# A change to a kernel

A Trainium2 kernel in Tile for eight cores. Each change is traced through the code before it is run; then its result is given, and at the end why.

## The inputs

From the reference program:

~~~python
D_MODEL = 1024
BATCH = 1
SEQ = 512
DEPTH = 1
PLE_DIM = 256
D_FF = 2816
POOL_WIDTH = 512
POOL_WINDOWS = (2, 4, 8, 16)
POOL_GROUPS = len(POOL_WINDOWS)
POOL_GROUP_DIM = POOL_WIDTH // POOL_GROUPS
HEAD_DIM = 64
N_Q_HEADS = 8
N_KV_HEADS = 2
Q_PER_KV = N_Q_HEADS // N_KV_HEADS
ATTN_WIDTH = N_Q_HEADS * HEAD_DIM
KV_WIDTH = N_KV_HEADS * HEAD_DIM
WINDOW = 128
BLOCK = 128
MIX_IN = POOL_WIDTH + ATTN_WIDTH + 2 * KV_WIDTH
MIX_OUT = POOL_WIDTH + ATTN_WIDTH
EPS = 1e-6
NEG_INF = -1e30
kernel_name = "hymba_pool_swa_sink_macaron_ple"
_drawn_inputs = setup_float32
def setup_float32(seed: int = 0) -> dict:
    key = jax.random.key(0)
    ks = jax.random.split(key, 24)
    f32 = jnp.float32
    def w(k, shape, fan_in):
        return jax.random.normal(k, shape, f32) * (fan_in ** -0.5)
    def gain(k, shape):
        return 1.0 + 0.05 * jax.random.normal(k, shape, f32)
    L = DEPTH
    return {
        "x": jax.random.normal(ks[0], (BATCH, SEQ, D_MODEL), f32),
        "p": jax.random.normal(ks[1], (DEPTH, BATCH, SEQ, PLE_DIM), f32),
        "ffn1_norm": gain(ks[2], (L, D_MODEL)),
        "ffn1_w_gate": w(ks[3], (L, D_MODEL, D_FF), D_MODEL),
        "ffn1_w_up": w(ks[4], (L, D_MODEL, D_FF), D_MODEL),
        "ffn1_w_down": w(ks[5], (L, D_FF, D_MODEL), D_FF),
        "mix_norm": gain(ks[6], (L, D_MODEL)),
        "w_in": w(ks[7], (L, D_MODEL, MIX_IN), D_MODEL),
        "pool_w": w(ks[8], (L, POOL_GROUPS, POOL_GROUP_DIM, POOL_GROUP_DIM), POOL_GROUP_DIM),
        "pool_scale": gain(ks[9], (L, POOL_WIDTH)),
        "q_norm": gain(ks[10], (L, HEAD_DIM)),
        "k_norm": gain(ks[11], (L, HEAD_DIM)),
        "attn_sinks": jax.random.normal(ks[12], (L, N_Q_HEADS), f32),
        "pool_out_norm": gain(ks[13], (L, POOL_WIDTH)),
        "attn_out_norm": gain(ks[14], (L, ATTN_WIDTH)),
        "w_out": w(ks[15], (L, MIX_OUT, D_MODEL), MIX_OUT),
        "ffn2_norm": gain(ks[16], (L, D_MODEL)),
        "ffn2_w_gate": w(ks[17], (L, D_MODEL, D_FF), D_MODEL),
        "ffn2_w_up": w(ks[18], (L, D_MODEL, D_FF), D_MODEL),
        "ffn2_w_down": w(ks[19], (L, D_FF, D_MODEL), D_FF),
        "ple_norm": gain(ks[20], (L, D_MODEL)),
        "w_ple_gate": w(ks[21], (L, D_MODEL, D_MODEL), D_MODEL),
        "w_ple_proj": w(ks[22], (L, PLE_DIM, D_MODEL), PLE_DIM),
    }
def setup_float32(seed=0):
    import zlib
    import numpy as np
    out = dict(_drawn_inputs(seed))
    spreads = {}
    factors = {'attn_sinks': 6.033, 'ffn2_norm': 4.132, 'ple_norm': 8.0}
    for name, (base, spread) in spreads.items():
        noise = np.random.default_rng([zlib.crc32(name.encode()), seed]).standard_normal(out[name].shape)
        drawn = base * np.exp(spread * noise) if base else spread * noise
        out[name] = __import__('jax').numpy.asarray(drawn.astype(out[name].dtype))
    for name, factor in factors.items():
        out[name] = (out[name] * factor).astype(out[name].dtype)
    return out
def setup_inputs():
    return {k: jnp.asarray(v).astype(jnp.bfloat16) for k, v in setup_float32(0).items()}
~~~

## The kernel

This version passes the check below.

~~~python
import numpy as np
import ml_dtypes
import concourse.bass as bass
from concourse import mybir
BF = mybir.dt.bfloat16
F32 = mybir.dt.float32
I32 = mybir.dt.int32
ALU = mybir.AluOpType
ACT = mybir.ActivationFunctionType
AX = mybir.AxisListType
G8 = [list(range(8))]
EPS = 1e-6
MAGIC = 1594953885.75
RS_A = 2.25330494
RS_B = 2.28251861
WINDOWS = (2, 4, 8, 16)
def input_shard_spec():
    c8 = ("core_a", "core_b", "hbm")
    return {
        "ffn1_w_gate": (None, None, c8),
        "ffn1_w_up": (None, None, c8),
        "ffn1_w_down": (None, c8, None),
        "ffn2_w_gate": (None, None, c8),
        "ffn2_w_up": (None, None, c8),
        "ffn2_w_down": (None, c8, None),
    }
def _tables():
    sel = np.zeros((128, 2, 32), np.float32)
    for p in range(128):
        for m in range(2):
            sel[p, m, 16 * m + p % 16] = 0.25
    blk = np.zeros((128, 128), np.float32)
    blk[:64, :64] = 1 / 64
    blk[64:, 64:] = 1 / 64
    rep = np.zeros((128, 128), np.float32)
    for j in range(4):
        rep[j, 32 * j:32 * j + 32] = 1.0
    cst = np.concatenate([np.eye(128, dtype=np.float32), blk, sel.reshape(128, 64), rep], axis=1)
    quad = np.zeros((128, 128), np.float32)
    for p in range(128):
        quad[p, p % 32::32] = 1.0 / 1024
    r = np.arange(32)[:, None]
    kk = np.arange(160)[None, :]
    band = (kk > r) & (kk <= r + 128)
    masks = np.zeros((9, 128, 160), np.float32)
    cnt = np.zeros((9, 128, 128), np.float32)
    for c in range(9):
        ok = band & (kk >= (128 - 32 * c if c < 8 else 0))
        masks[c] = np.tile(np.where(ok, 0.0, -1e30), (4, 1))
        for g, w in enumerate(WINDOWS):
            pos = np.arange(32) + (32 * c if c < 8 else 256)
            cnt[c, :, 32 * g:32 * g + 32] = 1.0 / np.minimum(pos + 1, w)
    return cst.astype(ml_dtypes.bfloat16), quad, masks.astype(ml_dtypes.bfloat16), cnt
def kernel(tc, ins, outs):
    nc = tc.nc
    out = outs[0]
    cst_np, quad_np, masks_np, cnt_np = _tables()
    cst_d = nc.inline_tensor(cst_np, "cst_tab")
    quad_d = nc.inline_tensor(quad_np, "quad_tab")
    mask_d = nc.inline_tensor(masks_np, "mask_tab")
    cnt_d = nc.inline_tensor(cnt_np, "cnt_tab")
    with (
        tc.manual_schedule(engines={mybir.EngineType.PE, mybir.EngineType.Pool, mybir.EngineType.SP}),
        tc.sbuf_pool(name="w", bufs=1) as wp,
        tc.sbuf_pool(name="a", bufs=2) as ap,
        tc.psum_pool(name="pgu", bufs=3) as pgu,
        tc.psum_pool(name="px", bufs=1) as pxp,
        tc.psum_pool(name="pm", bufs=2) as pm,
    ):
        V, S, T, SP, G = nc.vector, nc.scalar, nc.tensor, nc.sync, nc.gpsimd
        def wt(shape, dt, name):
            return wp.tile(shape, dt, name=name)
        def bank(ch, shape, dt=F32):
            return pm.tile(shape, dt, name=f"m{ch}", tag=f"m{ch}")
        x = ins["x"]
        xt = {}
        xv = [x[0, ch * 256:(ch + 1) * 256, :].rearrange("(s m r) d -> m s r d", m=2, r=16) for ch in range(2)]
        xtt = [wt([128, 2, 1024], BF, f"xt{ch}") for ch in range(2)]
        for ch in range(2):
            for m in range(2):
                xt[ch, m] = xtt[ch][:, m, :]
        w1g = wt([128, 8, 352], BF, "w1g")
        w1u = wt([128, 8, 352], BF, "w1u")
        w2g = wt([128, 8, 352], BF, "w2g")
        w2u = wt([128, 8, 352], BF, "w2u")
        w1d = wt([128, 3, 1024], BF, "w1d")
        w2d = wt([128, 3, 1024], BF, "w2d")
        cst = wt([128, 448], BF, "cst")
        ident = cst[:, 0:128]
        blk = cst[:, 128:256]
        sel = cst[:, 256:320].rearrange("p (m r) -> p m r", m=2)
        rep = cst[:, 320:448]
        gr1 = wt([8, 128], BF, "gr1")
        def load_gu(tile, name, k0, k1):
            src = ins[name][0].rearrange("(k p) f -> p k f", p=128)
            SP.dma_start(out=tile[:, k0:k1, :], in_=src[:, k0:k1, :])
        def load_d(tile, name):
            src = ins[name][0]
            SP.dma_start(out=tile[:, 0:2, :], in_=src[0:256].rearrange("(k p) f -> p k f", p=128))
            SP.dma_start(out=tile[0:96, 2, :], in_=src[256:352])
        def rows(ap_, name):
            G.dma_start(out=ap_, in_=ins[name][0].rearrange("(k p) -> k p", p=128))
        SP.dma_start(out=xt[0, 0], in_=xv[0][0])
        S.dma_start(out=xt[0, 1], in_=xv[0][1])
        rows(gr1[:], "ffn1_norm")
        SP.dma_start(out=cst[:], in_=cst_d[:, :])
        load_gu(w1g, "ffn1_w_gate", 0, 2)
        load_gu(w1u, "ffn1_w_up", 0, 2)
        load_gu(w1g, "ffn1_w_gate", 2, 5)
        load_gu(w1u, "ffn1_w_up", 2, 5)
        load_gu(w1g, "ffn1_w_gate", 5, 8)
        load_gu(w1u, "ffn1_w_up", 5, 8)
        for m in range(2):
            SP.dma_start(out=xt[1, m], in_=xv[1][m])
        load_d(w1d, "ffn1_w_down")
        gr = wt([64, 128], BF, "gr")
        xown = wt([64, 1024], BF, "xown")
        onef = wt([1, 128], F32, "onef")
        epsf = wt([1, 32], F32, "epsf")
        sk = wt([128, 2], F32, "sk")
        one1k = wt([128, 128], BF, "one1k")
        one512 = wt([128, 128], BF, "one512")
        H = wt([128, 20, 192], BF, "H")
        V.memset(gr[:], 0.0)
        V.memset(one1k[:], 1.0 / 1024)
        V.memset(one512[:], 1.0 / 512)
        V.memset(onef[:], 1.0)
        V.memset(epsf[:], EPS)
        V.memset(H[:, 0:4, :], 0.0)
        oneb = wt([128, 128], BF, "oneb")
        V.memset(oneb[:], 1.0)
        win = wt([128, 8, 1280], BF, "win")
        wo = wt([128, 8, 1024], BF, "wo")
        wpg = wt([128, 8, 1024], BF, "wpg")
        wpp = xtt[0]
        w_in = ins["w_in"][0].rearrange("(k p) f -> p k f", p=128)
        SP.dma_start(out=win[:, :, 1024:1280], in_=w_in[:, :, 1024:1280])
        SP.dma_start(out=win[:, :, 0:512], in_=w_in[:, :, 0:512])
        pw = wt([128, 4, 128], BF, "pw")
        SP.dma_start(out=pw[:], in_=ins["pool_w"][0].rearrange("g c d -> c g d"))
        pid_v = nc.vector.partition_id()
        early = wt([128, 1], BF, "early")
        V.tensor_copy(early[:], oneb[:, bass.ds(pid_v, 1)])
        snk = wt([4, 2], BF, "snk")
        mkl = wt([128, 2, 160], BF, "mkl")
        icnt = wt([128, 2, 128], F32, "icnt")
        quad = wt([128, 128], F32, "quad")
        pown = wt([64, 256], BF, "pown")
        def pool_loads():
            pid_g = nc.gpsimd.partition_id()
            for ch in range(2):
                G.dma_start(out=xown[32 * ch:32 * ch + 32, :], in_=x[0, bass.ds(pid_g * 32 + 256 * ch, 32), :])
            rows(gr[8:16, :], "mix_norm")
            rows(gr[16:24, :], "ffn2_norm")
            rows(gr[24:32, :], "ple_norm")
            rows(gr[32:36, :], "pool_scale")
            rows(gr[36:40, :], "pool_out_norm")
            G.dma_start(out=gr[40:44, :].rearrange("j (g d) -> j g d", g=2),
                        in_=ins["attn_out_norm"][0].rearrange("(g j d) -> j g d", g=2, j=4))
            for i, name in ((44, "q_norm"), (45, "k_norm")):
                G.dma_start(out=gr[i:i + 1, :].rearrange("o (a d) -> o a d", a=2),
                            in_=ins[name][0:1, :].unsqueeze(1).broadcast_to((1, 2, 64)))
            G.dma_start(out=snk[:], in_=ins["attn_sinks"][0].rearrange("(g j) -> j g", g=2))
            G.dma_start(out=mkl[:, 0, :], in_=mask_d[bass.ds(pid_g, 1), :, :].rearrange("o p f -> (o p) f"))
            G.dma_start(out=mkl[:, 1, :], in_=mask_d[8, :, :])
            G.dma_start(out=icnt[:, 0, :], in_=cnt_d[bass.ds(pid_g, 1), :, :].rearrange("o p f -> (o p) f"))
            G.dma_start(out=icnt[:, 1, :], in_=cnt_d[8, :, :])
            G.dma_start(out=quad[:], in_=quad_d[:, :])
            for ch in range(2):
                G.dma_start(out=pown[32 * ch:32 * ch + 32, :], in_=ins["p"][0, 0, bass.ds(pid_g * 32 + 256 * ch, 32), :])
        def gate(tile, src):
            G.tensor_copy(tile[0:1, 0, 0:1], src)
        def load_wo(i):
            if i == 0:
                SP.dma_start(out=wo[:, 0:4, :], in_=ins["w_out"][0, 0:512, :].rearrange("(k p) n -> p k n", p=128))
            else:
                for g in range(2):
                    SP.dma_start(out=wo[64 * g:64 * g + 64, 4:8, :],
                                 in_=ins["w_out"][0, 512 + 256 * g:768 + 256 * g, :].rearrange("(j d) n -> d j n", j=4))
        gT = wt([128, 48], F32, "gT")
        def gcol(r0, n, w):
            return gT[:, r0:r0 + n].unsqueeze(2).broadcast_to((128, n, w))
        def small_setup():
            ps = pxp.tile([128, 64], BF, name="x", tag="x")
            T.transpose(ps[:], gr[:], ident[0:64, 0:64])
            V.tensor_copy(gT[:, 8:48], ps[:, 8:48])
            V.tensor_scalar(gT[:, 44:45], ps[:, 44:45], 0.125, None, ALU.mult)
            ps = pxp.tile([128, 2], F32, name="x", tag="x")
            T.matmul(ps[:], lhsT=rep[0:4, :], rhs=snk[:], start=True, stop=True)
            V.tensor_copy(sk[:], ps[:])
        def rsq(name, src, shape):
            r = ap.tile(shape, F32, name=name)
            t = ap.tile(shape, F32, name=name + "_t")
            V.tensor_scalar(r[:].bitcast(I32), src.bitcast(I32), -0.5, MAGIC, ALU.mult, ALU.add)
            V.tensor_tensor(t[:], r[:], r[:], ALU.mult)
            V.tensor_tensor(t[:], t[:], src, ALU.mult)
            V.scalar_tensor_tensor(t[:], t[:], -RS_A, t[:], ALU.add, ALU.mult)
            V.scalar_tensor_tensor(r[:], t[:], RS_B, r[:], ALU.add, ALU.mult)
            return r
        h1T = [wt([128, 8, 256], BF, f"h1T{ch}") for ch in range(2)]
        def x_stats(ch):
            ms = wt([128, 2], F32, f"xms{ch}")
            h = [xt[ch, m] for m in range(2)]
            junk = yss[0]
            S.activation(junk[:, 1, :], xt[ch, 1], ACT.Square, scale=1.0 / 32, accum_out=ms[:, 1:2])
            V.scalar_tensor_tensor(junk[:, 0, :], xt[ch, 0], 1.0 / 1024, xt[ch, 0], ALU.mult, ALU.mult, accum_out=ms[:, 0:1])
            V.tensor_scalar(ms[:], ms[:], EPS, None, ALU.add)
            r = rsq("rx", ms[:], [128, 2])
            V.tensor_scalar(h[0], xt[ch, 0], r[:, 0:1], None, ALU.mult)
            if ch == 0:
                S.activation(h[1], xt[ch, 1], ACT.Copy, scale=r[:, 1:2])
            else:
                V.tensor_scalar(h[1], xt[ch, 1], r[:, 1:2], None, ALU.mult)
            return h
        def x_trans(ch, h):
            hT = h1T[ch]
            if ch == 0:
                ps = pxp.tile([128, 8], BF, name="x", tag="x")
                T.transpose(ps[:], gr1[:], ident[0:8, 0:8])
                V.tensor_copy(gT[:, 0:8], ps[:])
            for kb in range(4):
                ps = bank(kb % 2, [128, 2, 256], BF)
                for k2 in range(2):
                    k = kb * 2 + k2
                    for m in range(2):
                        T.transpose(ps[:, k2, 128 * m:128 * m + 128], h[m][:, 128 * k:128 * k + 128], ident)
                k = 2 * kb
                V.tensor_scalar(hT[:, k, :], ps[:, 0, :], gT[:, k:k + 1], None, ALU.mult)
                S.activation(hT[:, k + 1, :], ps[:, 1, :], ACT.Copy, scale=gT[:, k + 1:k + 2])
        MT = ((0, 128), (128, 128), (256, 96))
        def ffn_gu(rhs, wg, wu, aT, k_outer):
            pss = {}
            def mm(mt, k):
                o, sz = MT[mt]
                if k == 0:
                    pss[mt] = pgu.tile([128, 2, 256], F32, name="gu", tag="gu")
                ps = pss[mt]
                T.matmul(ps[:sz, 0, :], lhsT=wg[:, k, o:o + sz], rhs=rhs(k), start=(k == 0), stop=(k == 7), skip_group_check=True)
                T.matmul(ps[:sz, 1, :], lhsT=wu[:, k, o:o + sz], rhs=rhs(k), start=False, stop=(k == 7), skip_group_check=True)
            def act(mt):
                sz = MT[mt][1]
                ps = pss[mt]
                t = ap.tile([128, 256], F32, name="tanh")
                S.activation(t[:sz], ps[:sz, 0, :], ACT.Tanh, scale=0.5)
                V.scalar_tensor_tensor(t[:sz], t[:sz], 1.0, ps[:sz, 0, :], ALU.add, ALU.mult)
                V.tensor_tensor(aT[:sz, mt, :], t[:sz], ps[:sz, 1, :], ALU.mult)
            if k_outer:
                for k in range(5):
                    for mt in range(3):
                        mm(mt, k)
                    yield
                for mt in range(3):
                    for k in range(5, 8):
                        mm(mt, k)
                    act(mt)
                    if mt == 1:
                        yield
                yield
            else:
                for mt in range(3):
                    for k in range(8):
                        mm(mt, k)
                        if k == 1 and mt > 0:
                            act(mt - 1)
                        if k % 2 == 1:
                            yield
                act(2)
        def ffn_down(aT, wd, ys, yr, cc, sem):
            inc = 0
            for m in range(2):
                for h in range(2):
                    ps = pgu.tile([128, 512], F32, name="gu", tag="gu")
                    for mt in range(3):
                        sz = MT[mt][1]
                        T.matmul(ps[:], lhsT=aT[:sz, mt, 128 * m:128 * m + 128], rhs=wd[:sz, mt, 512 * h:512 * h + 512],
                                 start=(mt == 0), stop=(mt == 2))
                    dst = ys[:, m, 512 * h:512 * h + 512]
                    if h == 0:
                        V.tensor_copy(dst, ps[:])
                    else:
                        S.copy(dst, ps[:])
                    if not (m == 1 and h == 1):
                        if h == 1:
                            inc += cc.remote_dma_broadcast_einops(yr[:, m, :], ys[:, m, :], remote_sem=sem,
                                                                  rearrange="R (S r) f -> S (R r) f")
                        yield
            inc += cc.remote_dma_broadcast_einops(yr[:, 1, :], ys[:, 1, :], remote_sem=sem,
                                                  rearrange="R (S r) f -> S (R r) f")
            cc.wait_inc(sem, inc, acquire=[yr[:]])
            yield
        aTs = {}
        yrs = {}
        for ch in range(2):
            aTs[0, ch] = aTs[1, ch] = wt([128, 3, 256], BF, f"aT{ch}")
            for st in range(2):
                yrs[st, ch] = wt([128, 2, 1024], BF, f"yr{st}{ch}")
        yss = [wt([128, 2, 1024], BF, "ys")] * 2
        hdst = [H[:, 4 + 8 * ch:12 + 8 * ch, :] for ch in range(2)]
        hs = [wt([128, 192], BF, f"hs{ch}") for ch in range(2)]
        h2 = [wt([128, 8, 32], BF, f"h2{ch}") for ch in range(2)]
        h2all = [wt([128, 8, 8, 32], BF, f"h2all{ch}") for ch in range(2)]
        x2h = [wt([128, 8, 32], BF, f"x2h{ch}") for ch in range(2)]
        x2l = [wt([128, 8, 32], BF, f"x2l{ch}") for ch in range(2)]
        x1T = wt([128, 8, 2, 32], F32, "x1T")
        mg = wt([128, 8, 2, 32], BF, "mg")
        og_ = h1T
        o_ = [wt([128, 256], BF, f"o{ch}") for ch in range(2)]
        pph = [wt([128, 256], F32, f"pph{ch}") for ch in range(2)]
        def ffn(st, ch, rhs, cc, sem, k_outer=False):
            wg, wu, wd = ((w1g, w1u, w1d), (w2g, w2u, w2d))[st]
            yield from ffn_gu(rhs, wg, wu, aTs[st, ch], k_outer)
            yield from ffn_down(aTs[st, ch], wd, yss[ch], yrs[st, ch], cc, sem)
        def xsum(ps, yr):
            for m in range(2):
                for k in range(8):
                    T.matmul(ps[:, k, 16 * m:16 * m + 16], lhsT=yr[:, m, 128 * k:128 * k + 128], rhs=sel[:, 0, 0:16],
                             start=False, stop=(k == 7 and m == 1), skip_group_check=True)
        def stat(dst, n, sq, one):
            for k in range(n):
                T.matmul(dst, lhsT=one[:], rhs=sq[:, k, :], start=False, stop=False, skip_group_check=True)
            T.matmul(dst, lhsT=onef[0:1, :], rhs=epsf[0:1, :], start=False, stop=True, skip_group_check=True)
        def mid(ch, cc, sem_h):
            yr = yrs[0, ch]
            psx = bank(ch, [128, 9, 32])
            for k in range(8):
                T.matmul(psx[:, k, :], lhsT=xown[:, 128 * k:128 * k + 128], rhs=ident[0:64, 32 * ch:32 * ch + 32],
                         start=(k == 0), stop=False, skip_group_check=True)
            xsum(psx, yr)
            xsq = ap.tile([128, 8, 32], BF, name="xsq")
            S.activation(xsq[:], psx[:, 0:8, :], ACT.Square)
            x1g = ap.tile([128, 8, 32], BF, name="x1g")
            V.tensor_tensor(x1g[:, 0:4, :], psx[:, 0:4, :], gcol(8, 4, 32), ALU.mult)
            V.tensor_tensor(x1g[:, 4:8, :], psx[:, 4:8, :], gcol(12, 4, 32), ALU.mult)
            S.copy(x1T[:, :, ch, :], psx[:, 0:8, :])
            yield
            pss = psx[:, 8, :]
            pk = bank(ch, [128, 7, 32])
            offs = [1024, 1152, 0, 128, 256, 384]
            def proj(t):
                for k in range(8):
                    T.matmul(pk[:, t, :], lhsT=win[:, k, offs[t]:offs[t] + 128], rhs=x1g[:, k, :],
                             start=(t == 0 and k == 0), stop=(k == 7), skip_group_check=True)
            proj(0)
            ksq = ap.tile([128, 32], BF, name="ksq")
            S.activation(ksq[:], pk[:, 0, :], ACT.Square)
            stat(pss, 8, xsq, one1k)
            e1 = ap.tile([128, 32], F32, name="e1")
            V.tensor_scalar(e1[:], pss, EPS, None, ALU.mult)
            e1r = ap.tile([1, 4, 32], F32, name="e1r")
            V.tensor_copy(e1r[:], e1[0:1, :].unsqueeze(1).broadcast_to((1, 4, 32)))
            yield
            proj(1)
            proj(2)
            yield
            T.matmul(pk[:, 6, :], lhsT=blk, rhs=ksq[:], start=False, stop=True, skip_group_check=True)
            rk0 = ap.tile([128, 32], F32, name="rk0")
            V.tensor_tensor(rk0[:], e1[:], pk[:, 6, :], ALU.add)
            rk = rsq("rk", rk0[:], [128, 32])
            R = rsq("R", pss, [128, 32])
            for t in range(3, 6):
                proj(t)
            V.scalar_tensor_tensor(hs[ch][:, 0:32], pk[:, 0, :], gT[:, 45:46], rk[:], ALU.mult, ALU.mult)
            V.tensor_tensor(hs[ch][:, 32:192].rearrange("p (t r) -> p t r", t=5), pk[:, 1:6, :],
                            R[:].unsqueeze(1).broadcast_to((128, 5, 32)), ALU.mult)
            inc = cc.remote_dma_broadcast_einops(hdst[ch], hs[ch][:], remote_sem=sem_h, repeat="R p f -> S p R f")
            cc.wait_inc(sem_h, inc, acquire=[hdst[ch]])
            yield
            pq = bank(ch, [128, 5, 32])
            for k in range(8):
                for j in range(4):
                    for g in range(2):
                        c0 = 512 + 256 * g + 64 * j
                        T.matmul(pq[64 * g:64 * g + 64, j, :], lhsT=win[:, k, c0:c0 + 64], rhs=x1g[:, k, :],
                                 start=(j == 0 and k == 0), stop=(k == 7), tile_position=(0, 64 * g), skip_group_check=True)
                if k == 3:
                    yield
            qsq = ap.tile([128, 4, 32], BF, name="qsq")
            S.activation(qsq[:], pq[:, 0:4, :], ACT.Square)
            qn = ap.tile([128, 4, 32], BF, name="qn")
            V.tensor_scalar(qn[:], pq[:, 0:4, :], gT[:, 44:45], None, ALU.mult)
            yield
            v2 = pq[:, 4, 0:2]
            T.matmul(v2, lhsT=qsq[:].rearrange("p j r -> p (j r)"), rhs=blk[:, 0:128:64], start=False, stop=False,
                     skip_group_check=True)
            T.matmul(v2, lhsT=e1r[:].rearrange("p j r -> p (j r)"), rhs=onef[0:1, 0:2], start=False, stop=True,
                     skip_group_check=True)
            kw = ap.tile([128, 5, 32], BF, name="kw")
            vw = ap.tile([128, 5, 32], BF, name="vw")
            uw = ap.tile([128, 4, 2, 32], BF, name="uw")
            V.tensor_copy(kw[:], H[:, bass.ds(pid_v + 8 * ch, 5), 0:32])
            rq = rsq("rq", v2, [128, 2])
            sv = ap.tile([128, 2], F32, name="sv")
            V.tensor_tensor(sv[:], rq[:], v2, ALU.mult)
            V.tensor_tensor(sv[:], sv[:], sk[:], ALU.mult)
            yield
            V.tensor_copy(vw[:], H[:, bass.ds(pid_v + 8 * ch, 5), 32:64])
            V.tensor_copy(uw[:].rearrange("p g s r -> p s g r"),
                          H[:, bass.ds(pid_v + (8 * ch + 3), 2), 64:192].rearrange("p s (g r) -> p s g r", g=4))
            kwf = kw[:].rearrange("p a b -> p (a b)")
            vwf = vw[:].rearrange("p a b -> p (a b)")
            P = ap.tile([128, 2, 161], BF, name="P")
            nm = ap.tile([128, 2], F32, name="nm")
            ss = ap.tile([128, 2], F32, name="ss")
            for g in range(2):
                psS = bank(ch, [128, 161])
                T.matmul(psS[:, 0:160], lhsT=ident, rhs=mkl[:, ch, :], start=True, stop=False, skip_group_check=True)
                V.tensor_copy(psS[:, 160:161], sv[:, g:g + 1])
                for j in range(4):
                    T.matmul(psS[32 * j:32 * j + 32, 0:160], lhsT=qn[64 * g:64 * g + 64, j, :],
                             rhs=kwf[64 * g:64 * g + 64, :], start=False, stop=True, skip_group_check=True,
                             tile_position=(64 * g, 32 * j))
                V.tensor_reduce(nm[:, g:g + 1], psS[:], AX.X, ALU.max, negate=True)
                V.tensor_tensor(nm[:, g:g + 1], nm[:, g:g + 1], rq[:, g:g + 1], ALU.mult)
                S.activation(P[:, g, :], psS[:], ACT.Exp, bias=nm[:, g:g + 1], scale=rq[:, g:g + 1], accum_out=ss[:, g:g + 1])
                V.reciprocal(ss[:, g:g + 1], ss[:, g:g + 1])
                V.tensor_scalar(P[:, g, 0:160], P[:, g, 0:160], ss[:, g:g + 1], None, ALU.mult)
            yield
            psV = bank(ch, [128, 2, 128], BF)
            for h in range(2):
                T.transpose(psV[0:80, h, :], vwf[:, 80 * h:80 * h + 80], ident)
            vT = ap.tile([128, 2, 128], BF, name="vT")
            S.copy(vT[0:80], psV[0:80])
            pp, yv, ysq = pool_branch(ch, uw)
            yield
            psT = bank(ch, [128, 4, 128], BF)
            pT = ap.tile([128, 4, 128], BF, name="pT")
            for g in range(2):
                for h in range(2):
                    T.transpose(psT[0:80, 2 * g + h, :], P[:, g, 80 * h:80 * h + 80], ident)
                V.tensor_copy(pT[0:80, 2 * g:2 * g + 2], psT[0:80, 2 * g:2 * g + 2])
            pool_norm(ch, pp, yv, ysq)
            yield
            po = bank(ch, [128, 4, 32])
            for g in range(2):
                for h in range(2):
                    T.matmul(po[64 * g:64 * g + 64], lhsT=vT[0:80, h, 64 * g:64 * g + 64], rhs=pT[0:80, 2 * g + h, :],
                             start=(h == 0), stop=(h == 1), skip_group_check=True)
            osq = ap.tile([128, 4, 32], BF, name="osq")
            V.tensor_tensor(mg[:, 4:8, ch, :], po[:], gcol(40, 4, 32), ALU.mult)
            S.activation(osq[:], po[:], ACT.Square)
            stat(pp[:, 9, :], 4, osq, one512)
            V.tensor_copy(st2[:, ch, :], pp[:, 9, :])
            yield
        def pool_branch(ch, uw):
            pp = pxp.tile([128, 10, 32], F32, name="x", tag="x")
            first = True
            for g, w in enumerate(WINDOWS):
                uf = uw[:, g].rearrange("p s r -> p (s r)")
                for jj in range(w):
                    T.matmul(pp[:, g, :], lhsT=pw[:, g, :], rhs=uf[:, 32 - jj:64 - jj], start=first, stop=(jj == w - 1),
                             skip_group_check=True)
                    first = False
                T.matmul(pp[:, 4 + g, :], lhsT=pw[:, g, :], rhs=uf[:, 32:64], start=False, stop=True, skip_group_check=True)
            yv = ap.tile([128, 4, 32], F32, name="yv")
            V.tensor_tensor(yv[:], pp[:, 0:4, :], icnt[:, ch, :].rearrange("p (g r) -> p g r", g=4), ALU.mult)
            V.tensor_tensor(yv[:], yv[:], pp[:, 4:8, :], ALU.subtract)
            V.tensor_tensor(yv[:], yv[:], gcol(32, 4, 32), ALU.mult)
            ysq = ap.tile([128, 4, 32], BF, name="ysq")
            S.activation(ysq[:], yv[:], ACT.Square)
            V.tensor_tensor(yv[:], yv[:], gcol(36, 4, 32), ALU.mult)
            return pp, yv, ysq
        def pool_norm(ch, pp, yv, ysq):
            stat(pp[:, 8, :], 4, ysq, one512)
            rn = rsq("rn", pp[:, 8, :], [128, 32])
            V.tensor_tensor(mg[:, 0:4, ch, :], yv[:], rn[:].unsqueeze(1).broadcast_to((128, 4, 32)), ALU.mult)
        def wout(ps, k):
            for d in range(8):
                T.matmul(ps[:, d], lhsT=wo[:, k, 128 * d:128 * d + 128], rhs=mg[:, k],
                         start=(d == 0 and k % 4 == 0), stop=(k % 4 == 3), skip_group_check=True)
        def wout_pool():
            p2b = bank(0, [128, 8, 2, 32])
            for k in range(4):
                wout(p2b, k)
            V.tensor_tensor(x1T[:], x1T[:], p2b[:], ALU.add)
        def finish_mid(cc, semg):
            rn2 = rsq("rn2", st2[:], [128, 2, 32])
            p2a = bank(0, [128, 8, 2, 32])
            for k in range(4, 8):
                wout(p2a, k)
            x2 = wt([128, 8, 2, 32], F32, "x2")
            V.tensor_tensor(x2[:], p2a[:], rn2[:].unsqueeze(1).broadcast_to((128, 8, 2, 32)), ALU.mult)
            V.tensor_tensor(x2[:], x2[:], x1T[:], ALU.add)
            xsq2 = wt([128, 8, 2, 32], BF, "xsq2")
            S.activation(xsq2[:], x2[:], ACT.Square)
            xg2 = x1T
            V.tensor_tensor(xg2[:], x2[:], gT[:, 16:24].unsqueeze(2).unsqueeze(3).broadcast_to((128, 8, 2, 32)), ALU.mult)
            yield
            ps2 = bank(1, [128, 2, 32])
            for k in range(8):
                T.matmul(ps2[:], lhsT=one1k[:], rhs=xsq2[:, k], start=(k == 0), stop=False, skip_group_check=True)
            for ch in range(2):
                T.matmul(ps2[:, ch, :], lhsT=onef[0:1, :], rhs=epsf[0:1, :], start=False, stop=True, skip_group_check=True)
            R2 = rsq("R2", ps2[:], [128, 2, 32])
            for ch in range(2):
                V.tensor_tensor(h2[ch][:], xg2[:, :, ch, :], R2[:, ch, :].unsqueeze(1).broadcast_to((128, 8, 32)), ALU.mult)
                inc = cc.remote_dma_broadcast_einops(h2all[ch][:], h2[ch][:], remote_sem=semg[ch], repeat="R p k r -> S p R k r")
                cc.wait_inc(semg[ch], inc, acquire=[h2all[ch][:]])
            for ch in range(2):
                V.tensor_copy(x2h[ch][:], x2[:, :, ch, :])
                V.tensor_tensor(x2l[ch][:], x2[:, :, ch, :], x2h[ch][:], ALU.subtract)
            yield
        st2 = wt([128, 2, 32], F32, "st2")
        def ple_proj():
            ps = pxp.tile([128, 2, 64], BF, name="x", tag="x")
            for k in range(2):
                T.transpose(ps[:, k, :], pown[:, 128 * k:128 * k + 128], ident[0:64, 0:64])
            pT = wt([128, 2, 64], BF, "plT")
            V.tensor_copy(pT[:], ps[:])
            for ch in range(2):
                pq = pxp.tile([128, 256], F32, name="x", tag="x")
                for k in range(2):
                    for q in range(4):
                        T.matmul(pq[32 * q:32 * q + 32, :], lhsT=pT[:, k, 32 * ch:32 * ch + 32],
                                 rhs=wpp[:, k, 256 * q:256 * q + 256], start=(k == 0), stop=(k == 1),
                                 tile_position=(0, 32 * q), skip_group_check=True)
                S.activation(pph[ch][:], pq[:], ACT.Copy, scale=0.5)
        def ple(ch, cc, sem):
            yr = yrs[1, ch]
            px = pxp.tile([128, 9, 32], F32, name="x", tag="x")
            T.matmul(px[:, 0:8, :], lhsT=ident, rhs=x2h[ch][:], start=True, stop=False, skip_group_check=True)
            T.matmul(px[:, 0:8, :], lhsT=ident, rhs=x2l[ch][:], start=False, stop=False, skip_group_check=True)
            pxr = bank(ch, [128, 256])
            for q in range(4):
                o = pxr[32 * q:32 * q + 32]
                for i, xx in enumerate((x2h[ch], x2l[ch])):
                    for dd in range(2):
                        T.matmul(o[:, 128 * dd:128 * dd + 128], lhsT=xx[:, 2 * q + dd, :], rhs=ident,
                                 start=(i == 0 and dd == 0), stop=False, tile_position=(0, 32 * q), skip_group_check=True)
            yield
            for m in range(2):
                for q in range(4):
                    T.matmul(pxr[32 * q:32 * q + 32, :], lhsT=sel[:, m, :], rhs=yr[:, m, 256 * q:256 * q + 256],
                             start=False, stop=(m == 1), tile_position=(0, 32 * q), skip_group_check=True)
            xsum(px, yr)
            junk = ap.tile([128, 256], F32, name="gt")
            sq = ap.tile([128, 1], F32, name="sq")
            S.activation(junk[:], pxr[:], ACT.Square, accum_out=sq[:])
            x3g = ap.tile([128, 8, 32], BF, name="x3g")
            V.tensor_tensor(x3g[:], px[:, 0:8, :], gcol(24, 8, 32), ALU.mult)
            yield
            T.matmul(px[:, 8, 0:1], lhsT=quad[:], rhs=sq[:], start=False, stop=True, skip_group_check=True)
            pg = bank(ch, [128, 256])
            for k in range(8):
                for q in range(4):
                    T.matmul(pg[32 * q:32 * q + 32, :], lhsT=x3g[:, k, :], rhs=wpg[:, k, 256 * q:256 * q + 256],
                             start=(k == 0), stop=(k == 7), tile_position=(0, 32 * q), skip_group_check=True)
            r0 = ap.tile([128, 1], F32, name="r0")
            V.tensor_scalar(r0[:], px[:, 8, 0:1], EPS, None, ALU.add)
            R3 = rsq("R3", r0[:], [128, 1])
            V.tensor_scalar(R3[:], R3[:], 0.5, None, ALU.mult)
            t = ap.tile([128, 256], F32, name="gt")
            S.activation(t[:], pg[:], ACT.Tanh, scale=R3[:])
            V.scalar_tensor_tensor(t[:], t[:], 1.0, pph[ch][:], ALU.add, ALU.mult)
            V.tensor_tensor(o_[ch][:], t[:], pxr[:], ALU.add)
            inc = cc.remote_dma_broadcast_einops(og_[ch][:], o_[ch][:], remote_sem=sem, repeat="R p f -> S p R f")
            cc.wait_inc(sem, inc, acquire=[og_[ch][:]])
            yield
        def store(ch):
            ov = out[0, 256 * ch:256 * ch + 256, :].rearrange("(c r) (q f) -> q r c f", r=32, q=4)
            for q in range(4):
                (SP if q % 2 == 0 else S).dma_start(out=ov[q], in_=og_[ch][32 * q:32 * q + 32])
        def run(g, n=10 ** 6):
            for _ in range(n):
                try:
                    next(g)
                except StopIteration:
                    return False
            return True
        def weave(a, b, na, nb):
            la = lb = True
            while la and lb:
                la = run(a, na)
                lb = run(b, nb)
            return la, lb
        def play(order, **gens):
            for c in order:
                run(gens[c], 1)
        def warm(n):
            ps = pgu.tile([128, 512], F32, name="gu", tag="gu")
            for i in range(n):
                T.matmul(ps[:, 0:384], lhsT=oneb[:], rhs=H[:, 0:2, :], start=True, stop=True)
        def rhs2(h):
            return lambda k: h[:, :, k, :].rearrange("p s (m r) -> p m s r", m=2)
        outs1 = [yrs[0, 0][:], yrs[0, 1][:], hdst[0], hdst[1], h2all[0][:], h2all[1][:], yrs[1, 0][:]]
        with tc.collective(replica_groups=G8, shared_outs=outs1, sems=7, stream="p") as cc:
            sems = cc.sems
            pool_loads()
            warm(18)
            hx0 = x_stats(0)
            x_trans(0, hx0)
            f1a = ffn(0, 0, lambda k: h1T[0][:, k, :], cc, sems[0], True)
            run(f1a, 6)
            hx1 = x_stats(1)
            run(f1a, 1)
            x_trans(1, hx1)
            run(f1a)
            gate(wo, yss[0][0:1, 1, 0:1])
            SP.dma_start(out=win[:, :, 512:1024], in_=w_in[:, :, 512:1024])
            load_wo(0)
            load_wo(1)
            small_setup()
            f1b = ffn(0, 1, lambda k: h1T[1][:, k, :], cc, sems[1])
            mA = mid(0, cc, sems[2])
            play("fffafafaafafaffaffffffff", f=f1b, a=mA)
            run(f1b)
            gate(w2g, yss[0][0:1, 1, 0:1])
            load_gu(w2g, "ffn2_w_gate", 0, 8)
            load_gu(w2u, "ffn2_w_up", 0, 8)
            load_d(w2d, "ffn2_w_down")
            SP.dma_start(out=wpp[:], in_=ins["w_ple_proj"][0].rearrange("(k p) n -> p k n", p=128))
            mB = mid(1, cc, sems[3])
            play("abababababbbb", a=mA, b=mB)
            run(mA)
            gate(wpg, hs[1][0:1, 64:65])
            for i in range(2):
                SP.dma_start(out=wpg[:, 4 * i:4 * i + 4, :],
                             in_=ins["w_ple_gate"][0].rearrange("(k p) n -> p k n", p=128)[:, 4 * i:4 * i + 4, :])
            run(mB)
            wout_pool()
            fm = finish_mid(cc, (sems[4], sems[5]))
            run(fm)
            ple_proj()
            warm(10)
            f2a = ffn(1, 0, rhs2(h2all[0]), cc, sems[6])
            run(f2a)
        with tc.collective(replica_groups=G8, shared_outs=[yrs[1, 1][:], og_[0][:], og_[1][:]], sems=3, stream="q") as cc:
            f2b = ffn(1, 1, rhs2(h2all[1]), cc, cc.sems[0])
            pA = ple(0, cc, cc.sems[1])
            play("hhhhhhphhhhhhhh", h=f2b, p=pA)
            run(f2b)
            run(pA)
            store(0)
            pB = ple(1, cc, cc.sems[2])
            run(pB)
            store(1)
~~~

## The check

Each version is built for the chip and then run in the instruction-level simulator with its race detector on. The run must end, and the outputs must be finite and agree with the reference within bounds. A version can fail by a data race, a semaphore race, a deadlock, NaN or inf, wrong values, a read of memory that it has not written, or a refusal by the build. The simulator fills memory that was never written with NaN and refuses most reads of bytes that still belong to an earlier tile. Tile gives a tile its slot at its first write; tiles of one tag take their slots in the order in which the code first writes them, while other ready work may be reordered; a deadlock over slots is found when the kernel is built.

## Change 1, to the kernel above

~~~diff
--- before.py
+++ after.py
@@ -146,8 +146,8 @@
         icnt = wt([128, 2, 128], F32, "icnt")
         quad = wt([128, 128], F32, "quad")
         pown = wt([64, 256], BF, "pown")
+        pid_g = nc.gpsimd.partition_id()
         def pool_loads():
-            pid_g = nc.gpsimd.partition_id()
             for ch in range(2):
                 G.dma_start(out=xown[32 * ch:32 * ch + 32, :], in_=x[0, bass.ds(pid_g * 32 + 256 * ch, 32), :])
             rows(gr[8:16, :], "mix_norm")
@@ -275,7 +275,7 @@
                         T.matmul(ps[:], lhsT=aT[:sz, mt, 128 * m:128 * m + 128], rhs=wd[:sz, mt, 512 * h:512 * h + 512],
                                  start=(mt == 0), stop=(mt == 2))
                     dst = ys[:, m, 512 * h:512 * h + 512]
-                    if h == 0:
+                    if h == m:
                         V.tensor_copy(dst, ps[:])
                     else:
                         S.copy(dst, ps[:])
@@ -377,7 +377,7 @@
             qsq = ap.tile([128, 4, 32], BF, name="qsq")
             S.activation(qsq[:], pq[:, 0:4, :], ACT.Square)
             qn = ap.tile([128, 4, 32], BF, name="qn")
-            V.tensor_scalar(qn[:], pq[:, 0:4, :], gT[:, 44:45], None, ALU.mult)
+            S.activation(qn[:], pq[:, 0:4, :], ACT.Copy, scale=gT[:, 44:45])
             yield
             v2 = pq[:, 4, 0:2]
             T.matmul(v2, lhsT=qsq[:].rearrange("p j r -> p (j r)"), rhs=blk[:, 0:128:64], start=False, stop=False,
@@ -393,9 +393,9 @@
             V.tensor_tensor(sv[:], rq[:], v2, ALU.mult)
             V.tensor_tensor(sv[:], sv[:], sk[:], ALU.mult)
             yield
-            V.tensor_copy(vw[:], H[:, bass.ds(pid_v + 8 * ch, 5), 32:64])
-            V.tensor_copy(uw[:].rearrange("p g s r -> p s g r"),
-                          H[:, bass.ds(pid_v + (8 * ch + 3), 2), 64:192].rearrange("p s (g r) -> p s g r", g=4))
+            G.tensor_copy(vw[:], H[:, bass.ds(pid_g + 8 * ch, 5), 32:64])
+            G.tensor_copy(uw[:].rearrange("p g s r -> p s g r"),
+                          H[:, bass.ds(pid_g + (8 * ch + 3), 2), 64:192].rearrange("p s (g r) -> p s g r", g=4))
             kwf = kw[:].rearrange("p a b -> p (a b)")
             vwf = vw[:].rearrange("p a b -> p (a b)")
             P = ap.tile([128, 2, 161], BF, name="P")
@@ -427,7 +427,7 @@
             for g in range(2):
                 for h in range(2):
                     T.transpose(psT[0:80, 2 * g + h, :], P[:, g, 80 * h:80 * h + 80], ident)
-                V.tensor_copy(pT[0:80, 2 * g:2 * g + 2], psT[0:80, 2 * g:2 * g + 2])
+                (V.tensor_copy if g == 0 else S.copy)(pT[0:80, 2 * g:2 * g + 2], psT[0:80, 2 * g:2 * g + 2])
             pool_norm(ch, pp, yv, ysq)
             yield
             po = bank(ch, [128, 4, 32])
@@ -496,8 +496,8 @@
                 inc = cc.remote_dma_broadcast_einops(h2all[ch][:], h2[ch][:], remote_sem=semg[ch], repeat="R p k r -> S p R k r")
                 cc.wait_inc(semg[ch], inc, acquire=[h2all[ch][:]])
             for ch in range(2):
-                V.tensor_copy(x2h[ch][:], x2[:, :, ch, :])
-                V.tensor_tensor(x2l[ch][:], x2[:, :, ch, :], x2h[ch][:], ALU.subtract)
+                G.tensor_copy(x2h[ch][:], x2[:, :, ch, :])
+                G.tensor_tensor(x2l[ch][:], x2[:, :, ch, :], x2h[ch][:], ALU.subtract)
             yield
         st2 = wt([128, 2, 32], F32, "st2")
         def ple_proj():
@@ -598,10 +598,11 @@
             SP.dma_start(out=win[:, :, 512:1024], in_=w_in[:, :, 512:1024])
             load_wo(0)
             load_wo(1)
-            small_setup()
             f1b = ffn(0, 1, lambda k: h1T[1][:, k, :], cc, sems[1])
             mA = mid(0, cc, sems[2])
-            play("fffafafaafafaffaffffffff", f=f1b, a=mA)
+            play("fffff", f=f1b)
+            small_setup()
+            play("fafafaafaaffaffafffaaa", f=f1b, a=mA)
             run(f1b)
             gate(w2g, yss[0][0:1, 1, 0:1])
             load_gu(w2g, "ffn2_w_gate", 0, 8)
@@ -609,8 +610,8 @@
             load_d(w2d, "ffn2_w_down")
             SP.dma_start(out=wpp[:], in_=ins["w_ple_proj"][0].rearrange("(k p) n -> p k n", p=128))
             mB = mid(1, cc, sems[3])
-            play("abababababbbb", a=mA, b=mB)
             run(mA)
+            run(mB, 4)
             gate(wpg, hs[1][0:1, 64:65])
             for i in range(2):
                 SP.dma_start(out=wpg[:, 4 * i:4 * i + 4, :],
~~~

### Trace

1. Hunks in diff order.
 - `pid_g` is created before `pool_loads` instead of inside it.
 - `ffn_down`: `if h == m` picks V or S for the evacuation of `gu` banks into `ys`.
 - `qn` moves from V to S (reads `pq`, bank tag m0/m1, and `gT[:, 44:45]`).
 - `vw` and `uw` are copied from `H` by G, indexed with `pid_g`.
 - The `pT` half for g=1 is copied by S from `psT`.
 - `x2h` and `x2l` are produced by G from `x2`.
 - `small_setup()` moves after five steps of `f1b`, and the play string changes.
 - The a/b weave of `mA` and `mB` becomes `run(mA)` and then `run(mB, 4)`, before `gate(wpg, ...)`.

2. `pid_g`: who reads it? `pool_loads` closes over it and is called later, inside the collective; `mid` closes over it and is generated later still. The assignment `pid_g = nc.gpsimd.partition_id()` comes before both. The value lives in Pool registers, and every user of it is a G instruction. `pid_v` is likewise made outside the collective and used only by V. No name is missing and no engine reads a foreign register.

3. `h == m`: (m,h) = (0,0) V, (0,1) S, (1,0) S, (1,1) V. Each writes its own 512 columns of `ys[:, m]`. The broadcast of `ys[:, 0]` is emitted after (0,0) and (0,1); that of `ys[:, 1]` after (1,0) and (1,1). Each reads bytes of both engines, and Tile tracks both writers. The sources are separate fp32 PSUM tiles, and SBUF bf16 is a legal destination for either engine. Nothing uninitialised is sent.

4. `qn` on S: `S.activation(qn[:], pq[:, 0:4, :], ACT.Copy, scale=gT[:, 44:45])`. The scale is a [128,1] fp32 SBUF column and the input is PSUM; the Trainium skill page on ScalarE allows per-partition scale operands. `gT[:, 44:45]` is written twice by `small_setup`, first the block 8:48 and then the 0.125 product; the reader follows in the emitted order if `small_setup` precedes a6 (step 8 checks this). `qsq` reads the same bank on the same engine. The value is unchanged.

5. `vw`, `uw` on G. Sources and outputs are SBUF, so the ban on PSUM for GpSimd is not touched. Bounds with pid 0..7: ch 0 reads slots pid..pid+4 and pid+3..pid+4, so at most 11. Ch 1 reads 8+pid..12+pid, so at most 19 of 20. `H[:, 0:4]` is memset; slots 4..11 and 12..19 come from broadcasts with `acquire=[hdst[ch]]`.
 Could the copy read before arrival? `cc.wait_inc(sem_h, inc, acquire=[hdst[ch]])` is emitted in a4, the copies in a8, so the acquire orders the G read just as it orders the V read for `kw`. Could the broadcast into `hdst[1]` overwrite what `mA` reads? `mA` stops at slot 11 and `hdst[1]` starts at 12. The access is [p, s, g, r], three free dims, with r contiguous on both sides. The consumers are PE matmuls and transposes, for which Tile makes the semaphores.

6. Does Pool, now in program order with blocking copies, close a cycle between cores? Steps of `mid`: a1 sum, a2 stat, a3 proj, a4 `hs` broadcast, a5 half of q, a6 `qn`, a7 `sv`, a8 windows and scores, a9 `psV` and pool, a10 `psT`, a11 `st2`. Steps of `f1b`: 12 from `ffn_gu` and 4 from `ffn_down`.
 New order: f1–f5, `small_setup`, f6 a1 f7 a2 f8 a3 a4 f9 a5 a6 f10 f11 a7 f12 f13 a8 f14 f15 f16 a9 a10 a11.
 The a8 copies wait for every core's a4 broadcast. On each core a4 depends on a1, hence on stream 0 sent by `f1a`, which is emitted whole before this string. The `ys` broadcasts of `f1b` at f14 and f16 stand behind the a8 copies on Pool if Pool issues them, but nothing in a1..a8 needs `yrs[0, 1]`. Each wait points to something emitted earlier on all cores, so the graph has no back edge.

7. PSUM slots under this order. Tag m0 has 2 slots: `psx` 0, `pk` 1, `pq` 0, `psS` g=0 1, `psS` g=1 0, `psV` 1, `psT` 0, `po` 1. `pq` needs the reads of `pss` ended by a4's `rsq("R", ...)`; `psS` g=1 needs the reads of `v2`, done in a7; `po` needs `S.copy(vT[0:80], ...)`, emitted in a9. All stand earlier in emission.
 Tag `gu`, 3 slots: mt 0..2, then four down tiles. `act(2)` is emitted in f13 before the first down tile, and its inputs do not depend on `mA`. Tag `x`, 1 slot: the `small_setup` tiles close with V copies, then `pp` of `mA` from a9 to a11, then `pp` of `mB` in its ninth step. Since `run(mA)` precedes all of `mB`, the two never overlap.

8. `small_setup` late: f1–f5 read `h1T[1]`, `w1g` and `w1u`, and `act(0)` falls within f5; none reads `gT[:, 8:48]` or `sk`. a1 reads `gcol(8, 4, 32)`, after the setup. `x_trans` reads `gT[:, 0:8]`, written by `V.tensor_copy(gT[:, 0:8], ps[:])`. The move leaves every reader behind its writer, which also closes the question of step 4.

9. `gate(wpg, hs[1][0:1, 64:65])`: is that element written? `run(mB, 4)` runs through b4, where `hs[ch][:, 32:192]` is written; column 64 lies inside. b1 reads `yrs[0, 1]`, whose wait was emitted in f16. The `wpg` loads on SP wait for the gate; SP carries nothing in front of it that needs `wpg`. The later `run(mB)` finishes b5..b11 before `wout_pool`, and `mg` and `st2` are complete for both chunks.

10. `pT` halves: V reads `psT` for g=0 while PE transposes g=1 into the bank, and S then reads it. V and S on one bank and quadrant would collide even as two readers, by the Trainium skill page on PSUM. The Tile rule serialises any same-bank pair of two engines within a tensor, so PE, V and S take turns. The copies write disjoint halves of `pT[0:80]`, and `po` reads only those 80 partitions.

11. `x2h`, `x2l` on G: `x2` is fp32 SBUF, written by V in the step before and not rewritten. `x2l` reads `x2h` from the preceding Pool instruction. GpSimd does not treat consecutive instructions as a barrier between its cores, but both touch the same partition in the same core, and Tile tracks the RAW besides. Mixed fp32 and bf16 inputs go through the ordinary fp32 path. If the cast rounds differently, `x2l` takes up the remainder. Pool reaches these after the `h2all` sends; if the waits sit on Pool too, each follows its own send on every core.

12. Weighing: no fault was found on any path. The riskiest new access is G's dynamic read of `H` in a8, closed by `cc.wait_inc(sem_h, inc, acquire=[hdst[ch]])` emitted in a4 and by the slot bounds 11 and 19. What remains uncertain is the engine placement of the collective calls. The forecast is a pass.

Verdict before the run: it passes the check (chance of passing: 86 in 100).

### Result

The version passed the check.

## Why change 1 passed

A near version read memory that it had not written, or went out of bounds:

~~~text
concourse.bass_interp.WorkerFailure: Worker process crashed during simulation: 1 (exit code 1), 2 (exit code 1), 3 (exit code 1), 4 (exit code 1), 5 (exit code 1), 6 (exit code 1), 7 (exit code 1), 8 (exit code 1)
Worker 1 raised RuntimeError: Attempt to read data for sbuf tensor hs1_180 (id: 46) accessed memory that's uninitialized
(The other workers' errors are in this exception's `raised`, and on stderr.)
~~~

From that version to this one:

~~~diff
--- before.py
+++ after.py
@@ -612,4 +612,5 @@
             mB = mid(1, cc, sems[3])
             run(mA)
+            run(mB, 4)
             gate(wpg, hs[1][0:1, 64:65])
             for i in range(2):
~~~

The weakest point is `gate(wpg, hs[1][0:1, 64:65])`, a Pool copy whose source must already have a writer.

The old weave `play("abababababbbb", a=mA, b=mB)` gave `mB` eight steps before the gate. The change removes the weave, and after `run(mA)` only `run(mB, 4)` keeps the order. The yields of `mid` put `hs[ch][:, 0:32]` and `hs[ch][:, 32:192]` in the fourth step, so column 64 is written and the gate has a producer to wait for. Steps 5 to 11 follow at `run(mB)`, before `wout_pool()`.

The near version differs by that single line. There `run(mA)` is followed directly by the gate, no step of `mB` has been emitted, and nothing has written `hs[1]`. Its message names exactly that tensor: "sbuf tensor hs1_180 (id: 46) accessed memory that's uninitialized". The rule, that unwritten bytes may not be read, comes from the check and this message; that the writer is absent comes from the code.

The new Pool reads of `H` also hold: slots reach at most 11 and 19 of 0..19, and `cc.wait_inc(sem_h, inc, acquire=[hdst[ch]])` in the fourth step makes the later reads of that buffer wait.

On a chip. No chip run of this version is shown, and a pass in the simulator leaves that open.

The trace in hindsight. The forecast was right. Step 9 decided it: it asked whether the gated element is written, and four steps of `mB` do reach the `hs` writes. The recounts hold: `mid` has 11 steps, `f1b` has 16, and the new strings give `f1b` 5 + 11 and `mA` 11.

Steps 6 and 11 left open which engine issues the collective calls and whether "the waits sit on Pool too". By default `wait_inc` executes nothing and holds no engine, so the second doubt falls. The pass shows no deadlock under the actual placement of the sends. Step 11's remark on differing cast rounding was a guess; the run's values were within bounds.

To carry over. When a change removes an interleaving of step generators, recount which step writes each buffer that a later gate or copy reads, and check that this step is still emitted before the read.
